# A change to a kernel

A Trainium2 kernel in Tile. Each change is traced through the code before it is run; then its result is given, and at the end why.

## The inputs

From the reference program:

~~~python
D_MODEL = 1024
BATCH = 1
SEQ = 512
DEPTH = 1
EPS = 1e-6
POOL_WINDOWS = (2, 4, 8, 16)
POOL_GROUPS = 4
POOL_WIDTH = D_MODEL // 2
POOL_GROUP_DIM = POOL_WIDTH // POOL_GROUPS
DN_HEADS = 8
DN_HEAD_DIM = 128
DN_WIDTH = DN_HEADS * DN_HEAD_DIM
CONV_WIDTH = 4
CHUNK = 64
PEER_HEADS = 8
N_KEYS = 128
N_EXPERTS = N_KEYS * N_KEYS
PEER_TOPK = 16
PEER_HALF = 128
PEER_QUERY_DIM = 2 * PEER_HALF
PEER_BLOCK = 64
SPLIT_POINTS = (
    POOL_WIDTH,
    POOL_WIDTH + 3 * DN_WIDTH,
    POOL_WIDTH + 4 * DN_WIDTH,
    POOL_WIDTH + 4 * DN_WIDTH + DN_HEADS,
    POOL_WIDTH + 4 * DN_WIDTH + 2 * DN_HEADS,
    POOL_WIDTH + 4 * DN_WIDTH + 2 * DN_HEADS + D_MODEL,
)
IN_COLS = POOL_WIDTH + 4 * DN_WIDTH + 2 * DN_HEADS + 2 * D_MODEL
SSD_HEADS = 16
SSD_HEAD_DIM = 64
SSD_INNER = SSD_HEADS * SSD_HEAD_DIM
SSD_GROUPS = 2
SSD_STATE = 128
SSD_CONV = 4
SSD_SCAN_CHUNK = CHUNK
CONV_DIM = SSD_INNER + 2 * SSD_GROUPS * SSD_STATE
SB_HEADS = 16
SB_HEAD_DIM = 64
SB_BLOCK = 128
def setup_inputs(seed=0):
    out = dict(first_inputs(seed))
    for name, value in second_inputs(seed + 1).items():
        if name != "x":
            out[name + "_2"] = value
    return out
def setup_inputs(seed=0):
    import zlib
    import numpy as np
    out = dict(_drawn_inputs(seed))
    spreads = {}
    factors = {'b_gate_2': 8.0, 'conv_b_2': 3.309}
    for name, (base, spread) in spreads.items():
        noise = np.random.default_rng([zlib.crc32(name.encode()), seed]).standard_normal(out[name].shape)
        drawn = base * np.exp(spread * noise) if base else spread * noise
        out[name] = __import__('jax').numpy.asarray(drawn.astype(out[name].dtype))
    for name, factor in factors.items():
        out[name] = (out[name] * factor).astype(out[name].dtype)
    return out
~~~

## The kernel

This version passes the check below. Parts that the changes do not touch are left out, as marked.

~~~python
from collections import deque
from contextlib import ExitStack
from itertools import zip_longest
import numpy as np
import concourse.bass as bass
import concourse.tile as tile
from concourse import mybir
F32 = mybir.dt.float32
F32R = mybir.dt.float32r
F16 = mybir.dt.float16
BF = mybir.dt.bfloat16
I32 = mybir.dt.int32
U32 = mybir.dt.uint32
AF = mybir.ActivationFunctionType
OP = mybir.AluOpType
# ... lines 16 to 20 left out
S, D = 512, 1024
NT = 4
# ... lines 23 to 32 left out
class Engine:
    def __init__(self, k, i, eng, per_elem):
        self.k, self.i, self.eng, self.per_elem, self.last = k, i, eng, per_elem, []
    def __getattr__(self, name):
        f = getattr(self.eng, name)
# ... lines 38 to 55 left out
                    outs.append(ap.name)
            cost = 0.07 + 0.065 * ("accum_out" in kw) + chained + n * self.per_elem
            self.last = outs
            k.done[self.i] = end = max(k.done[self.i], k.t, start) + cost
            for name in outs:
                k.ready[name] = self.i, end + 0.1
            return f(*args, **kw)
        return call
class Core:
    def __init__(self, k, nc):
        self.nc = nc
        self.vector, self.scalar = Engine(k, 0, nc.vector, 0.00106), Engine(k, 1, nc.scalar, 0.0009)
    def __getattr__(self, name):
        return getattr(self.nc, name)
class K:
    def __init__(self, tc, ctx, a, plan=None):
        self.tc, self.ctx, self.a = tc, ctx, a
# ... lines 73 to 83 stand in the diff
        self.n += 1
        return f"{s}_{self.n}"
    def dump(self, name, ap):
        if name in self.a:
            self.nc.sync.dma_start(out=self.a[name], in_=ap)
    def spawn(self, gen, delay=0.0, slack=1.5):
        task = [gen, self.t + delay, slack]
        self.bg.append(task)
        return task
    def when(self, t):
        while self.t < t and not self.forced:
            yield t - self.t
    def dve(self, lat=0.2):
        return self.when(self.done[0] + lat)
    def act(self, lat=0.2):
        return self.when(self.done[1] + lat)
    def step(self, task):
        try:
            d = next(task[0])
# ... lines 103 to 115 left out
    def drain(self, task):
        nested, self.nest = self.nest, True
        forced, self.forced = self.forced, self.forced or nested
        while task in self.bg:
            if task[1] > self.t and not nested:
                self.t = task[1]
                for o in list(self.bg):
                    if o is not task:
                        while o[1] <= self.t and self.step(o):
                            pass
            if task in self.bg:
                self.step(task)
        self.nest, self.forced = nested, forced
# ... lines 129 to 132 left out
    def mm(self, ps, l, r, **kw):
        n = 1
        for d in r.shape[1:]:
            n *= d
        self.nc.tensor.matmul(ps, l, r, **kw)
        self.t += max(n, 64) * (4 if r.dtype == F32 else 1) / 2400
        self.ready[ps.name] = None, self.t + 0.2
    def tr(self, ps, src, ident):
        self.nc.tensor.transpose(ps, src, ident)
        self.t += 0.11
        self.ready[ps.name] = None, self.t + 0.2
    @staticmethod
    def all(steps):
        for _ in steps:
            pass
    def rsqrt(self, pool, out, v, tag):
        self.all(self.rsqrt_steps(pool, out, v, tag))
# ... lines 150 to 169 left out
    def root_table(self):
        self.nc.scalar.preload_act_table_set("sqrt_and_others")
    def normed(self, v, pairs, two):
# ... lines 173 to 177 left out
        for k, (dst, src) in enumerate(pairs):
            if two and k % 2:
                self.nc.scalar.activation(dst, src, AF.Copy, scale=rs[:, k:k + 1])
# ... lines 181 to 188 left out
    def split(self, src, hi, lo, scale=None):
        nc = self.nc
        if scale is None:
            nc.scalar.copy(hi, src)
            nc.vector.tensor_tensor(lo, src, hi.bitcast(F32), OP.subtract)
        else:
            nc.scalar.activation(hi, src, AF.Copy if isinstance(scale, float) else AF.Identity, scale=scale)
            nc.vector.scalar_tensor_tensor(out=lo, in0=src, scalar=scale, in1=hi.bitcast(F32),
                                           op0=OP.mult, op1=OP.subtract)
    def fetch(self, i):
        if self.plan is None or i in self.fetched or i >= len(self.plan) or not self.raws:
            return
        name, idx = self.plan[i]
# ... lines 202 to 207 left out
    def part(self, i):
        if i in self.parted:
            return
        self.parted.add(i)
        if self.plan is not None:
            if i < len(self.plan):
                self.emit_part(i)
            return
        self.done[1] = max(self.done[1], self.t) + 0.07 + 1024 * self.nc.scalar.per_elem
        if self.l_dve(i):
            self.done[0] = max(self.done[0], self.t, self.done[1] + 0.1) + 0.07 + 1024 * self.nc.vector.per_elem
    def emit_part(self, i):
# ... lines 220 to 227 left out
        eng = self.nc.vector if self.l_dve(i) else self.nc.gpsimd
        low = lambda: eng.tensor_tensor(l, raw, h.bitcast(F32), OP.subtract)
        low() if self.late_low is None else self.late_low.append(low)
        self.parts[i] = (h, l)
        self.fetched[i] = None
        if self.more or any(raw is r for r in self.raw2):
            self.raws.append(raw)
    def ahead(self, part=True):
        if part:
            self.part(self.cur + 1)
        if self.plan is not None:
            for k in range(self.cur + 2, self.cur + 8):
                self.fetch(k)
    def slab(self, name, *idx):
        i = self.cur
        self.cur += 1
        self.rec.append((name, idx))
        assert self.plan is None or self.plan[i] == (name, idx)
        self.part(i)
        if self.plan is None:
            self.plan, self.counting = self.rec, False
            self.emit_part(i)
            self.plan, self.counting = None, True
        h, l = self.parts.pop(i)
        src = self.a[name][idx]
        if len(src.shape) == 3:
            c = src.shape[1]
            return h.rearrange("p (c w) -> p c w", c=c), l.rearrange("p (c w) -> p c w", c=c)
        return h, l
    def mm3(self, ps, terms, mid=None):
        n = 3 * len(terms)
        i = 0
        for (lh, ll, rh, rl) in terms:
            for l, r in ((lh, rh), (lh, rl), (ll, rh)):
                self.mm(ps, l, r, start=(i == 0), stop=(i == n - 1))
# ... lines 263 to 270 stand in the diff
        j = 0
        idxs = list(idxs)
        if self.pending:
            (feat, halves, lag, tag), self.pending = self.pending, None
            first, idxs, j = idxs[:2], idxs[2:], 2
            hl = [self.slab(name, first[0])]
            pss = [self.pmm.tile([128, 512], F32, name=self.nm("pf"), tag=tag[0], bufs=tag[1]) for _ in first]
            lag = (2, lag)
            tok = lambda x, half: x.rearrange("p (n t) -> p n t", n=NT)[:, half[0]:half[1] + 1:half[1] - half[0], :]
            for s in range(16 + lag[1]):
                if s == max(lag[1] - 4, 1):
                    hl.append(self.slab(name, first[1]))
                    self.cur -= 1
                if s == 10 and self.spare:
                    self.part(self.cur + 1)
                if s == 8:
                    self.all(self.prep.pop(0))
                if s < 16:
                    feat(s % 8, halves[s // 8])
                for jj in range(2):
                    k = s - lag[jj]
                    if 0 <= k < 16:
                        h, l = hl[jj]
                        c, half = k % 8, halves[k // 8]
                        for n, (x, y) in enumerate(((l, ah), (h, al), (h, ah))):
                            self.mm(tok(pss[jj], half), x[:, c, :], tok(y[:, c, :], half), start=(k == 0 and n == 0),
                                    stop=(k == 15 and n == 2), skip_group_check=True)
                    if k == 15:
                        self.ahead()
                        self.cur += 1 - jj
                        consume(jj, pss[jj])
                if s and self.prep and next(self.prep[0], self) is self:
                    self.prep.pop(0) if s > 8 else None
            while self.prep:
                self.all(self.prep.pop(0))
# ... lines 306 to 316 left out
    def proj_tok(self, name, i, act, consume, tag=("mm", 2), last=False):
# ... lines 318 to 325 left out
        for hf, t in order:
            if hf not in hl:
                hl[hf] = self.slab(name, i, hf)
                if last and hf:
                    self.cur -= 1
            h, l = hl[hf]
            sl = slice(t * 128, t * 128 + 128)
            for c in range(4):
                lh, ll = ah[:, 4 * hf + c, sl], al[:, 4 * hf + c, sl]
                for n, (x, y) in enumerate(((ll, h), (lh, l), (lh, h))):
                    self.mm(pst[t // per][:, t % per, :], x, y[:, c, :],
                            start=(hf == 0 and c == 0 and n == 0 and t % per == 0),
                            stop=(hf == 1 and c == 3 and n == 2 and t % per == per - 1),
                            skip_group_check=True)
            self.pump()
            if t == NT - 1:
                self.ahead(not last or hf == 0)
                if last and hf == 0:
                    self.cur += 1
            if hf == 1 and t % per == per - 1:
                consume(t + 1 - per, pst[t // per])
    def proj_wide(self, name, i, act, consume, last=False):
# ... lines 348 to 353 left out
        for q, t in order:
            if q not in hl:
                hl[q] = self.slab(name, i, q)
                if last and q == 3:
                    self.cur -= 1
# ... lines 359 to 365 left out
            if t == NT - 1:
                self.ahead(not last or q < 3)
                if last and q == 2:
                    self.cur += 1
            if q == 3:
                consume(t, pst[t])
    def feat(self, src, dh, dl, scale, pool=None):
        def chunk(c, tiles=range(NT)):
            ps = (pool or self.pmm).tile([128, 512], F32, name=self.nm("tp"), tag="tp", bufs=2)
            for t in tiles:
                self.tr(ps[:, t * 128:(t + 1) * 128], src[:, t, c * 128:(c + 1) * 128], self.ident)
            step = tiles[1] - tiles[0]
            ts = lambda x: x.rearrange("p (n t) -> p n t", n=NT)[:, tiles[0]:tiles[-1] + 1:step, :]
            self.split(ts(ps), ts(dh[:, c, :]), ts(dl[:, c, :]), scale(c))
        return chunk
    def silu2(self, dst, ps):
        self.nc.scalar.activation(dst, ps, AF.Tanh, scale=0.5)
        self.nc.vector.scalar_tensor_tensor(out=dst, in0=dst, scalar=1.0, in1=ps, op0=OP.add, op1=OP.mult)
    def softplus(self, pool, out, x, tag):
# ... lines 385 to 395 left out
        nc.scalar.activation(e, ab, AF.Exp, scale=-1.0)
# ... lines 397 to 406 left out
    def consts(self):
        nc, a = self.nc, self.a
        self.ctx.enter_context(self.tc.manual_schedule())
        cp = self.ctx.enter_context(self.tc.tile_pool(name="consts", bufs=1))
        self.cp = cp
        self.ident = cp.tile([128, 128], F32, name="ident")
# ... lines 413 to 418 left out
        self.big = self.ctx.enter_context(self.tc.tile_pool(name="big", bufs=1))
    def more_consts(self):
# ... lines 421 to 432 left out
        nc.vector.tensor_copy(self.identb, self.ident)
        yield
        self.pick = cp.tile([128, 16], F32R, name="pick")
        nc.vector.tensor_tensor(self.pick, self.ident[:, 0:16], self.ident[:, 32:48], OP.add)
        self.fold = cp.tile([128, 16], F32, name="fold")
        nc.vector.tensor_tensor(self.fold, self.ident[:, 0:16], self.ident[:, 16:32], OP.add)
# ... lines 439 to 448 left out
    def block1_(self):
        nc, a, tc = self.nc, self.a, self.tc
        vec = self.vec
        with ExitStack() as ctx:
# ... lines 453 to 461 left out
            def norm(t0):
                for t in (t0, t0 + 1):
                    nc.sync.dma_start(out=x_t[:, t, :], in_=a["x"][t * 128:(t + 1) * 128, :])
                    if t == 0:
                        nc.sync.dma_start(out=self.ident, in_=a["c_ident"])
# ... lines 467 to 482 left out
            self.root_table()
            first, second = norm(0), norm(2)
            next(first)
            nc.sync.dma_start(out=self.vec, in_=a["vec"])
            self.fetch(0)
            next(second)
            self.fetch(1)
            next(first)
            self.late_low = []
            self.part(0)
            self.prep = [second, self.more_consts(), narrow_cols()]
            self.all(first)
            for low in self.late_low:
                low()
            self.late_low = None
# ... lines 498 to 519 left out
            def gate_b(i):
# ... lines 521 to 526 left out
                def put_g(j, ps):
                    nc.scalar.activation(sg, ps, AF.Tanh, scale=0.5)
# ... lines 529 to 532 left out
            self.drain(bg0)
# ... lines 534 to 543 left out
            self.drain(bg1)
# ... lines 545 to 563 left out
            def put_h(i):
                def f(t, ps):
# ... lines 566 to 571 left out
                    if i == 1 and t % 2:
                        pairs = [(hn[:, k, :], h_out[:, k, :]) for k in (t - 1, t)]
                        self.prep = [self.normed(self.mean_eps(ss[:, t - 1:t + 1]), pairs, t == 1)]
                        if t == 1:
                            for _ in range(2):
                                next(self.prep[0])
                    elif i == 1 and t == 2:
                        self.part(self.cur + 1)
                        self.all(self.prep[0])
                return f
            self.root_table()
# ... lines 583 to 586 left out
    def narrow(self, xn, whl, out, bufs):
        xnh, xnl = xn
        ps = self.pmm.tile([128, 512], F32, name=self.nm("pn"), tag="sc", bufs=bufs)
        for c in range(8):
            self.mm(ps[0:32], whl[:, c, :], xnh[:, c, :], start=(c == 0), stop=False, skip_group_check=True)
            self.mm(ps[0:16], whl[:, c, 0:16], xnl[:, c, :], start=False, stop=(c == 7), skip_group_check=True)
# ... lines 593 to 597 left out
    def decay_rates(self, pba, narrow):
# ... lines 599 to 602 left out
        nc.scalar.activation(beta, pba[:, :, 0:8], AF.Exp, scale=-1.0)
# ... lines 604 to 624 left out
        nc.scalar.activation(ng, pg[:, 0, :], AF.Copy, scale=-1.0)
# ... lines 626 to 637 left out
    def conv(self, f, ps, base, nf, out, bias=None):
        nc, vec = self.nc, self.vec
        self.convs = [task for task in self.convs if task in self.bg]
        while len(self.convs) > (1 if len(out.shape) == 2 else 3):
            self.drain(self.convs.pop(0))
        cw = lambda j: vec[:, base + j * nf + f:base + j * nf + f + 1]
        y = self.wk.tile([128, 512], F32, name=self.nm("cy"), tag="cy", bufs=5)
        nc.scalar.activation(y, ps, AF.Identity, scale=cw(3), **({} if bias is None else dict(bias=bias)))
# ... lines 646 to 651 left out
        def silu():
            yield from self.dve(0.1)
            nc.scalar.activation(out, y, AF.Tanh, scale=0.5)
# ... lines 655 to 658 left out
    def pool_in(self, xn):
        nc, a, vec = self.nc, self.a, self.vec
        wk = self.wk
# ... lines 662 to 665 left out
        def pool(gi, xa):
# ... lines 667 to 680 left out
            nc.vector.scalar_tensor_tensor(out=p[:, 16:], in0=s[:, 32:], scalar=1.0 / win, in1=xa[:, 32:],
                                           op0=OP.mult, op1=OP.subtract)
            inv = self.row[:, R_INV + 16 * gi:R_INV + 16 * gi + 16]
            nc.vector.tensor_tensor(p[:, :16], s[:, 16:32], inv, OP.mult)
            nc.vector.tensor_tensor(p[:, :16], p[:, :16], xa[:, 16:32], OP.subtract)
            yield from self.dve(0.3)
            py = self.pmm.tile([128, 512], F32, name=self.nm("py"), tag="tp", bufs=2)
# ... lines 688 to 695 left out
    def pool_up(self, xn, merged, blocks):
        nc, wk = self.nc, self.wk
        yh, yl = self.yhl
        for i in blocks:
            sg = wk.tile([128, 528], F32, name=self.nm("sga"), tag="sg", bufs=4)[:, :512]
            def put_g(j, ps, sg=sg):
                nc.scalar.activation(sg, ps, AF.Tanh, scale=0.5)
# ... lines 703 to 706 left out
            if self.pool_last in self.bg:
                self.drain(self.pool_last)
# ... lines 709 to 727 left out
    def delta_qk(self, gi, g, xn, first, bg):
        nc, wk, sm, dn = self.nc, self.wk, self.sm, self.dn
# ... lines 730 to 733 left out
        def late(hh, j, silu):
            yield from silu
            pk = self.pmm.tile([128, NT, 128], F32, name=self.nm("pk"), tag="tp", bufs=2)
            for n in range(NT):
                self.tr(pk[:, n, :], qk[:, hh, n, j, :], self.ident)
# ... lines 739 to 744 left out
        def norms():
            while len(tasks) < 2 * HG or not self.forced and any(task in self.bg for task in tasks):
                yield 0.4
            for task in tasks:
                if task in self.bg:
                    self.drain(task)
# ... lines 751 to 774 left out
    def delta_v(self, gi, g, xn):
        nc, wk = self.nc, self.wk
        h0 = 4 * gi
        vs = g["vs"]
        def late(hh, vt, silu):
# ... lines 780 to 783 left out
            for n in range(NT):
                self.tr(pv[:, n, :], vt[:, n * 128:(n + 1) * 128], self.ident)
# ... lines 786 to 788 left out
        def putv(hh, ps):
            vt = wk.tile([128, 512], F32, name=self.nm("vt"), tag="cy", bufs=5)
            self.convs.append(self.spawn(late(hh, vt, self.conv(16 + h0 + hh, ps, V_CW, 24, vt))))
        self.proj_feat("w_in_t", range(20 + h0, 24 + h0), xn, putv)
    def delta_bg(self, gi, g, zs):
        nc, wk, sm, dn = self.nc, self.wk, self.sm, self.dn
# ... lines 795 to 833 left out
        W = wk.tile([128, 32, 32], F32, name=self.nm("W"), tag="W")
# ... lines 835 to 844 left out
        for m in range(31):
# ... lines 846 to 850 left out
            nc.vector.tensor_tensor(V[:, :nj, m + 1:], V[:, :nj, m + 1:], tmp, OP.subtract)
# ... lines 852 to 885 left out
        nc.scalar.activation(Uu[0:32, :, 32:64], pz[0:32], AF.Copy, scale=-1.0)
        nc.scalar.activation(Uu[64:96, :, 96:128], pz2[64:96], AF.Copy, scale=-1.0)
# ... lines 888 to 890 left out
        for u8 in range(2):
            us = slice(8 * u8, 8 * u8 + 8)
            pt = self.pmm.tile([64, 8, 64], F32, name=self.nm("pt64"), tag="sc", bufs=4)
            for u in range(8):
                self.tr(pt[:, u, :], Uu[0:64, 8 * u8 + u, 0:64], self.ident[0:64, 0:64])
# ... lines 896 to 908 left out
        for u8 in range(2):
# ... lines 910 to 916 left out
            nc.scalar.activation(Uu[0:64, us, 64:128], pz, AF.Copy, scale=-1.0)
# ... lines 918 to 991 left out
        for hh in range(HG):
            yield from self.when(made[hh])
            ps = self.pmm.tile([128, 512], F32, name=self.nm("tpo"), tag="sc", bufs=4)
            for t in range(NT):
                self.tr(ps[:, t * 128:(t + 1) * 128], vs[:, t, hh, :], self.ident)
# ... lines 997 to 1002 left out
    def peer_(self):
# ... lines 1004 to 1007 left out
        with ExitStack() as ctx:
# ... lines 1009 to 1017 left out
            wf = big.tile([128, D], F32, name="wf", tag="A")
            nc.sync.dma_start(out=wf, in_=a["brow"][:, B_FFN:B_FFN + D].to_broadcast([128, D]))
# ... lines 1020 to 1040 left out
            qs, made, gather = [], [], []
# ... lines 1042 to 1048 left out
            def selects():
                ready = deque()
                for hh in range(H1):
# ... lines 1052 to 1058 left out
                    for t in range(NT):
# ... lines 1060 to 1063 left out
                        if t == 0 and hh % 4 == 3:
                            yield from self.route(0, slice(hh - 3, hh + 1))
                            if hh == 3:
                                gather.append(self.spawn(self.gather(hn), slack=30.0))
                        if t == 2 and len(made) >= 2 * hh + 4 and made[2 * hh + 3] <= self.t:
                            ready.append(scores(hh + 1))
            def put_q(j, ps):
                if j == 0:
                    nc.vector.tensor_tensor(hn[:, 0, :], hn[:, 0, :], wf, OP.mult)
# ... lines 1073 to 1082 left out
            self.l_dve = lambda i: False
            sel = self.spawn(selects())
            self.proj_feat("w_q_t", range(16), (hnh, hnl), put_q)
            def chain():
                while sel in self.bg:
                    yield 1.0
                self.l_dve = lambda i: True
# ... lines 1090 to 1112 left out
            self.drain(routing)
# ... lines 1114 to 1123 left out
            def weigh(act, g):
                b4 = lambda t_: t_.rearrange("p n (b t) -> p b n t", t=32)
                w = wk.tile([128, 2, ND], F32, name=self.nm("wr"), tag="pr", bufs=1)
                whl = wk.tile([128, 2, 2, ND], F32R, name=self.nm("whl"), tag="st", bufs=2)
                nc.vector.tensor_tensor(b4(w), b4(act), g, OP.mult)
                nc.scalar.copy(whl[:, 0], w)
                nc.vector.tensor_tensor(whl[:, 1], w, whl[:, 0].bitcast(F32), OP.subtract)
                return [(whl[:, 0, k], whl[:, 1, k]) for k in range(2)]
            self.nup = 0
            def up(*items, then=None):
                hl = [self.slab("up_t", i) for i, _ in items]
                n = len(items)
                for t in range(3):
                    sl = slice(t * 128, t * 128 + 128)
                    for j, (_, (wh, wl)) in enumerate(items):
                        uh, ul = hl[j]
                        for k, (l, r) in enumerate(((wh, uh), (wh, ul), (wl, uh))):
                            for f in range(2):
                                self.mm(ys[t][:, f, :], l[:, sl], r[:, f * 512:(f + 1) * 512],
# ... lines 1143 to 1149 stand in the diff
                if self.nup == NE - 11:
                    self.more = False
                    self.raws = deque(r for r in self.raws if any(r is b for b in self.raw2))
                self.ahead()
                if self.nup == NE - 3:
# ... lines 1155 to 1161 stand in the diff
                if n0 < NE:
                    stage(load)
                else:
                    load()
                ib += 1
            ctx2.close()
            py = ctx.enter_context(tc.tile_pool(name="pps2", bufs=1, space=PSUM))
            ys = [py.tile([128, 2, 512], F32, name=f"y{t}") for t in range(1, NT)]
            self.pace = (NE * 18 * 512 / 2400 - self.pace2) / (256 - self.ngather)
            def pair(i):
                r = weigh(ar[:, (i // 4) % 2, i % 4:i % 4 + 2, :], gr[:, (i // 4) % 2, :, i % 4:i % 4 + 2, :])
# ... lines 1173 to 1179 stand in the diff
                up(two[0])
                if i == NE - 4:
# ... lines 1182 to 1203 stand in the diff
    def top16(self, *rows):
        nc = self.nc
        for src, tmp, vo, io in rows:
            nc.vector.max(out=vo[:, 0:8], in_=src)
        for src, tmp, vo, io in rows:
            nc.vector.max_index(out=io[:, 0:8], in_max=vo[:, 0:8], in_values=src)
        for src, tmp, vo, io in rows:
            nc.vector.match_replace(out=tmp, in_to_replace=vo[:, 0:8], in_values=src, imm_value=-3e38)
        for src, tmp, vo, io in rows:
            nc.vector.max(out=vo[:, 8:16], in_=tmp)
        for src, tmp, vo, io in rows:
            nc.vector.max_index(out=io[:, 8:16], in_max=vo[:, 8:16], in_values=tmp)
    def route(self, t, hs=slice(0, H1)):
        nc, wk = self.nc, self.wk
        W = lambda n, shp, dt=F32, b=1: wk.tile(shp, dt, name=self.nm(n), tag=n, bufs=b)
        nh = hs.stop - hs.start
# ... lines 1220 to 1232 left out
        nc.vector.tensor_tensor(flat(dz), flat(z)[:, :, 2:34], flat(z)[:, :, 0:32], OP.subtract)
# ... lines 1234 to 1246 left out
        nc.vector.tensor_tensor(gate, tv, tv[:, :, 0:1].to_broadcast(s8), OP.subtract)
# ... lines 1248 to 1289 left out
    def gates(self, t, Gd):
        nc, wk = self.nc, self.wk
        i12, gate = self.eidg
        W = lambda n, shp, dt=F32, b=1: wk.tile(shp, dt, name=self.nm(n), tag=n, bufs=b)
        yield from self.dve()
        ps = self.ptp.tile([128, 4, 128], F32, name=self.nm("pt3"), tag="tp", bufs=2)
        self.tr(ps[:, 0, :], i12[:, 0], self.ident)
        self.tr(ps[:, 1, :], i12[:, 1], self.ident)
        self.tr(ps[:, 2, :], gate.rearrange("p h k -> p (h k)"), self.ident)
        TI, TG = (W(n, [128, 64, 2, 2], F16) for n in ("TI", "TG"))
        part = lambda t_: t_.rearrange("p k (a b) -> p k a b", b=2)
        nc.scalar.copy(TI.rearrange("p a k b -> p k a b"), part(ps[:, 0:2]))
        hi, lo = TG[:, :, 0], TG[:, :, 1]
        g = ps[:, 2].rearrange("p (a b) -> p a b", b=2)
        nc.scalar.activation(hi, g, AF.Copy, scale=GS)
        yield 2.0
        nc.vector.scalar_tensor_tensor(out=lo, in0=g, scalar=GS, in1=hi, op0=OP.mult, op1=OP.subtract)
        def finish(b, s, stg, oh, o1):
            ps = self.ptp.tile([128, 8, 128], F32, name=self.nm("pg8"), tag="gb", bufs=2)
            for q in range(8):
                for k in range(2):
                    self.mm(ps[:, q], oh[:, q // 2, 1, q % 2::2], o1[:, q // 2, k, q % 2::2], start=(k == 0), stop=(k == 1))
            nc.scalar.activation(stg[:, :, 8 * s:8 * s + 8].rearrange("p i t -> p t i"), ps, AF.Copy, scale=1 / GS)
# ... lines 1313 to 1317 left out
        for b in range(4):
            stg = self.big.tile([128, 128, 32], F32, name=self.nm("stg"), tag="DH"[b % 2])
            for s in range(4):
                x, begin = 16 * b + 4 * s, self.t
                col = lambda t_: t_[:, x:x + 4].rearrange("p a k b -> p (a k) b")[:, :, None, :].to_broadcast(shp)
                oh = W("oh0", [128, 4, 2, 128], F32, 2).bitcast(F16)
                o1 = W("o12", [128, 4, 2, 128], F32, 2).bitcast(F16)
                flat = lambda t_: t_.rearrange("p a k (i b) -> p (a k) i b", b=2)
                nc.vector.tensor_tensor(flat(oh), iota, col(TI), OP.is_equal)
                nc.vector.tensor_tensor(flat(o1), oh[:, :, 0:1].to_broadcast([128, 4, 2, 256]), col(TG), OP.mult)
                yield from self.dve()
                finish(b, s, stg, oh, o1)
                yield from self.when(begin + self.gpace)
    def gather(self, hn):
        nc, a, wk = self.nc, self.a, self.wk
# ... lines 1333 to 1357 left out
        for n, (kind, s) in enumerate(items):
# ... lines 1359 to 1371 left out
            yield self.pace
# ... lines 1373 to 1380 left out
    def decay_rows(self, gr, gw, nh, bufs):
        nc = self.nc
        ps = self.pmm.tile([128, 512], F32, name=self.nm("pgr"), tag="sc", bufs=bufs)
# ... lines 1384 to 1386 left out
        nc.vector.tensor_tensor(gr[32:32 + nh], ps[32:32 + nh], gr[32:32 + nh].bitcast(F32), OP.subtract)
    def decay(self, pd, gr, nh, col, nb, out):
        nc = self.nc
        self.mm(pd, self.identb, self.mnegb[:, None, :].to_broadcast([128, NT, 128]),
                start=True, stop=False, skip_group_check=True)
        self.mm(pd, self.pick[:, col:col + 1].to_broadcast([128, 128]),
                gr.rearrange("p (n i) -> p n i", n=NT), start=False, stop=True, skip_group_check=True)
# ... lines 1394 to 1398 left out
    def block2_(self):
# ... lines 1400 to 1402 left out
        TK = lambda n, tag, dt=F32: big.tile([128, NT, D], dt, name=n, tag=tag)
        with ExitStack() as ctx:
# ... lines 1405 to 1408 left out
            xn = x2h, x2l = B8("x2h", "F", F32R), B8("x2l", "G", F32R)
            self.pending = self.feat(self.xs, x2h, x2l, lambda c: vec[:, V_NPRE + c:V_NPRE + c + 1]), ((1, 2), (0, 3)), 6, ("sc", 2)
            self.x2 = self.h
            self.spawn(self.block_input())
            self.wdt = wk.tile([128, 8, 32], F32R, name="ws2hl", tag="wshl")
            self.bc = wk.tile([128, 4, 512], F32, name="bc", tag="bc")
            self.bt = wk.tile([128, 2, NT, 128], F32, name="bt", tag="bt")
            third = big.tile([128, 2, 1024], F32R, name="third", tag="C")
            self.spare = third[:, 0], third[:, 1]
            zt, yt, vt, og = TK("zt", "A"), TK("yt", "B"), TK("v2t", "H"), B8("og", "D")
            late = None
            def turn(src, dst, copy, silu):
                yield from silu
                pt = self.pmm.tile([128, NT, 128], F32, name=self.nm("ptb"), tag="tp", bufs=2)
                for n in range(NT):
                    self.tr(pt[:, n, :], src[:, n * 128:(n + 1) * 128], self.ident)
# ... lines 1425 to 1430 stand in the diff
                    silu = turn(self.bc[:, j, :], self.bt[:, j], nc.scalar.copy, silu)
                self.convs.append(self.spawn(silu))
            self.proj_feat("w_in2_t", range(8, 12), xn, put_bc)
            self.scan_rates(xn)
            xt = TK("xt", "C")
            def put_xs(f, ps):
                nonlocal late
                y = wk.tile([128, 512], F32, name=self.nm("xsf"), tag="cy", bufs=5)
                silu = self.conv(f, ps, V_CW2, 12, y, bias=vec[:, V_CB2 + f:V_CB2 + f + 1])
                late = self.spawn(turn(y, xt[:, :, f * 128:(f + 1) * 128], nc.vector.tensor_copy, silu))
                self.convs.append(late)
            self.proj_feat("w_in2_t", range(0, 8), xn, put_xs)
            scan = self.spawn(self.scan(xt, yt, late))
            for i in range(4):
                self.proj_tok("w_z2_t", i, xn,
                              lambda t, ps, i=i: self.silu2(zt[:, t:t + 2, i * 256:i * 256 + 256], ps),
                              tag=("mm" if i else "sd", 2))
            for i in range(4):
                self.proj_tok("w_v2_t", i, xn,
                              lambda t, ps, i=i: nc.scalar.copy(vt[:, t:t + 2, i * 256:i * 256 + 256], ps))
            yf = {}
            norm = self.spawn(self.scan_norm(scan, yt, zt, yf, B8))
            self.proj_feat("w_in2_t", range(28, 36), xn, lambda j, ps: self.silu2(og[:, j, :], ps))
            sgs = [self.gate2(xn, 36 + i, i) for i in range(4)]
            self.drain(norm)
# ... lines 1456 to 1460 left out
                               nc.vector.scalar_tensor_tensor(out=merged[:, i, :], in0=sgs[i], scalar=1.0, in1=ps,
                                                              op0=OP.add, op1=OP.mult))
            self.dump("d_m1", merged)
        with ExitStack() as ctx:
            wk = self.wk = ctx.enter_context(tc.tile_pool(name="bwk", bufs=1))
            self.pmm = ctx.enter_context(tc.tile_pool(name="bps", bufs=1, space=PSUM))
            oh, ol = B8("oh2", "C", F32R), B8("ol2", "A", F32R)
            self.trilr = wk.tile([128, 128], F32R, name="trilr")
            nc.vector.scalar_tensor_tensor(out=self.trilr, in0=self.triu, scalar=-1.0, in1=self.ones, op0=OP.add,
                                           op1=OP.mult)
            nc.vector.tensor_tensor(self.trilr, self.trilr.bitcast(F32), self.ident, OP.subtract)
            self.nonesr = wk.tile([128, 128], F32R, name="nonesr")
            nc.vector.tensor_scalar(self.nonesr, self.ones, -1.0, None, op0=OP.mult)
            nc.scalar.preload_act_table_set("natural_log_exp_and_others")
            self.qk = {}
            lanes = [self.stick(s_, vt, og, oh, ol) for s_ in range(2)]
            klow = [wk.tile([128, 512], F32R, name=f"klow{s_}") for s_ in range(2)]
            for s_ in range(2):
                nc.vector.memset(klow[s_][64 - 64 * s_:128 - 64 * s_].bitcast(F32), 0.0)
            go = lambda s_: next(lanes[s_], None)
            def qk_slab(f, which, mid):
                def put(j, ps):
                    scale = (0.125, 1.0)[which]
                    T = lambda n, b=1: wk.tile([128, 512], F32R, name=self.nm(n), tag=f"{n}{which}", bufs=b)
                    hl, lo = (T("qa"), T("qb", 2 - which)), klow if which else [T("ql")] * 2
                    half = (slice(0, 64), slice(64, 128))
                    for s_ in range(2):
                        nc.scalar.activation(hl[s_][half[s_]], ps[half[s_]], AF.Copy, scale=scale)
                        if which:
                            nc.scalar.dma_start(out=hl[s_][half[1 - s_]].bitcast(F32), in_=hl[s_][half[s_]].bitcast(F32))
                    def rest():
                        for s_ in range(2):
                            nc.vector.scalar_tensor_tensor(out=lo[s_][half[s_]], in0=ps[half[s_]], scalar=scale,
                                                           in1=hl[s_][half[s_]].bitcast(F32), op0=OP.mult, op1=OP.subtract)
                        if not which:
                            for s_ in range(2):
                                nc.sync.dma_start(out=hl[s_][half[1 - s_]].bitcast(F32), in_=lo[s_][half[s_]].bitcast(F32))
                    self.rest = rest
                    self.qk[f, which] = hl, lo
# ... lines 1500 to 1510 left out
            for f in range(9):
                def mid0():
                    if f < 8:
                        go(0)
                    if f:
                        go(1)
                    if f < 8:
                        go(0)
                def mid1():
                    go(1)
                    go(0)
                    go(1)
                if f:
                    go(0)
                    if f < 8:
                        self.rest()
                filler(f + 1, 0, mid0)
                if f:
                    go(1)
                if f < 7:
# ... lines 1531 to 1536 stand in the diff
            self.dump("d_oh", oh.bitcast(F32))
            mh, ml = B8("m2h", "D", F32R), B8("m2l", "H", F32R)
            while len(sgs) < NG:
                sgs.append(self.gate2(xn, 44 + len(sgs), 8 + len(sgs)))
            for i in range(8):
                if i >= NG:
                    sgs.append(self.gate2(xn, 44 + i, 8 + i))
                def put_y(j, ps, i=i):
                    sg = sgs[i]
                    nc.vector.scalar_tensor_tensor(out=sg, in0=sg, scalar=1.0, in1=ps, op0=OP.add, op1=OP.mult)
                    nc.vector.tensor_tensor(merged[:, i, :], merged[:, i, :], sg, OP.add)
                    self.split(merged[:, i, :], mh[:, i, :], ml[:, i, :], 0.5)
                self.proj_feat("w_sb_t", [i], (oh, ol), put_y)
        with ExitStack() as ctx:
            wk = self.wk = ctx.enter_context(tc.tile_pool(name="cwk", bufs=1))
            self.pmm = ctx.enter_context(tc.tile_pool(name="cps", bufs=1, space=PSUM))
# ... lines 1553 to 1558 left out
            self.root_table()
# ... lines 1560 to 1573 left out
            def finish_after(t):
                if t == 1:
                    self.all(norms(0, 2))
                    finish(0)
                elif t == 2:
                    self.all(norms(2, 1))
                    finish(1)
                elif t == 3:
                    last = norms(3, 1)
                    next(last)
                    finish(2)
                    self.all(last)
                    finish(3, 2)
            def put_o(i):
                def f(t, ps):
                    sl = slice(i * 512, i * 512 + 512)
                    nc.scalar.activation(junk, ps, AF.Square, accum_out=ss[:, t, i:i + 1])
                    nc.vector.tensor_tensor(out[:, t, sl], ps, wpost[:, sl], OP.mult)
                    if i == 1:
                        finish_after(t)
# ... lines 1594 to 1601 stand in the diff
            self.nc.vector.scalar_tensor_tensor(out=self.xs[:, t, :], in0=v, scalar=1.0, in1=v, op0=OP.mult, op1=OP.mult,
                                                accum_out=acc)
        else:
            self.nc.scalar.activation(self.xs[:, t, :], v, AF.Square, accum_out=acc)
    def last_norms(self):
        self.square(1, 3)
        yield
        yield
        yield from self.norm_pair(0, 3)
    def norm_pair(self, t, u):
        nc = self.nc
        ss, v1 = self.ss2[:, :, t:u + 1:u - t], self.v1[:, t:u + 1:u - t]
        v = self.cp.tile([128, 2], F32, name=self.nm("me"), tag="me2", bufs=2)
        nc.vector.tensor_scalar(v1, ss[:, 0], 1.0 / D, EPS, op0=OP.mult, op1=OP.add)
        nc.vector.tensor_scalar(v, ss[:, 1], 1.0 / D, None, op0=OP.mult)
        nc.vector.scalar_tensor_tensor(out=v, in0=v1, scalar=EPS, in1=v, op0=OP.mult, op1=OP.add)
# ... lines 1618 to 1624 stand in the diff
            yield 2.0
    def scan_rates(self, xn):
        nc, a, sm, wk = self.nc, self.a, self.sm, self.wk
        pdt = self.pmm.tile([128, NT, 16], F32, name="pdt", tag="sc", bufs=2)
        narrow = self.narrow(xn, self.wdt, pdt, 2)
        sh = [128, NT, 16]
        T = lambda n, dt=F32: sm.tile(sh, dt, name=n)
        r = self.sr = {n: T(n) for n in ("dt", "ncs", "ecs", "egl", "dtd")}
        def rates():
            yield from narrow
            yield 0.8
            tb = T("tb2")
            rowb = lambda c: self.row[:, None, c:c + 16].to_broadcast(sh)
            nc.vector.tensor_tensor(tb, pdt, rowb(R_DTB2), OP.add)
            self.softplus(sm, r["dt"], tb, "sp2")
            ea = sm.tile([128, 16], F32, name="ea2")
            nc.scalar.activation(ea, self.row[:, R_AL2:R_AL2 + 16], AF.Exp)
# ... lines 1642 to 1653 left out
            nc.scalar.activation(r["ncs"], pg[:, 0, :], AF.Copy, scale=-1.0)
# ... lines 1655 to 1664 left out
        nc, wk, r, bc, bt = self.nc, self.wk, self.sr, self.bc, self.bt
# ... lines 1666 to 1761 left out
    def gate2(self, xn, slab, col, mid=None, fn=AF.Tanh):
        sg = self.wk.tile([128, 512], F32, name=self.nm("sg2"), tag="sg", bufs=4)
        self.proj_feat("w_in2_t", [slab], xn, lambda j, ps: self.nc.scalar.activation(
            sg, ps, fn, scale=0.5, bias=self.hbg[:, col:col + 1]), mid=mid)
        return sg
    def stick(self, s_, vt, og, oh, ol):
        nc, wk = self.nc, self.wk
        ds = slice(64 * s_, 64 * s_ + 64)
        seg = [(0, 512), (512, 384), (1024, 256), (896, 128)]
        parts = [slice(0, 512), slice(512, 1280)]
        W = lambda n, dt=F32: wk.tile([128, 1280], dt, name=self.nm(n), tag=n, bufs=1)
        for f in range(8):
            q, (k, kl) = self.qk[f, 0][0][s_], self.qk[f, 1]
            k, kl = k[s_], kl[s_]
            ps = self.pmm.tile([128, 3, 512], F32, name=self.nm("psb"), tag=f"sb{s_}", bufs=1)
            ps = ps.rearrange("p b c -> p (b c)")
            for kb in range(NT):
                c, n = seg[kb]
                self.mm(ps[:, c:c + 128], self.identb, self.msb, start=(kb != 3), stop=False, skip_group_check=True)
            for kb in range(NT):
                c, n = seg[kb]
                ks = slice(kb * 128, kb * 128 + 128)
                self.mm(ps[:, c:c + n], k[:, ks], q[:, kb * 128:512], start=False, stop=False, skip_group_check=True)
                self.mm(ps[:, c:c + n], kl[:, ks], q[:, kb * 128:512], start=False, stop=False, skip_group_check=True)
# ... lines 1786 to 1790 left out
                nc.scalar.activation(e[:, p], e[:, p], AF.Ln, bias=1.0)
            hi, lo = W("sbh", F32R), W("sbl", F32R)
            for p in parts:
                nc.vector.tensor_tensor(e[:, p], e[:, p], ps[:, p], OP.max)
                nc.vector.tensor_copy(hi[:, p], e[:, p])
                nc.vector.tensor_tensor(lo[:, p], e[:, p], hi[:, p].bitcast(F32), OP.subtract)
                if p is parts[0]:
                    yield
            yield
            for t_ in (hi, lo):
                for kb in range(NT):
                    c, n = seg[kb]
                    for kk in range(kb, NT):
                        cc, nn = seg[kk]
                        self.mm(ps[:, c + n - nn:c + n], self.trilr if kk == kb else self.nonesr, t_[:, cc:cc + nn],
                                start=False, stop=(kk == NT - 1 and t_ is lo), skip_group_check=True)
            e = W("sbw")
# ... lines 1808 to 1822 stand in the diff
        self.block1()
        self.peer()
        self.block2()
def tile_cols(w, width=128):
    k, n = w.shape
    return np.ascontiguousarray(w.reshape(k // 128, 128, n // width, width).transpose(2, 1, 0, 3))
def tile_tok(w):
    k, n = w.shape
    return np.ascontiguousarray(w.reshape(2, 4, 128, n // 256, 256).transpose(3, 0, 2, 1, 4))
def tile_wide(w):
    k, n = w.shape
    return np.ascontiguousarray(w.reshape(4, 2, 128, n // 512, 512).transpose(3, 0, 2, 1, 4))
def layout(inp):
    g = {k: np.asarray(v) for k, v in inp.items()}
    f32 = np.float32
    o = {}
    o["x"] = g["x"].reshape(S, D)
# ... lines 1840 to 1888 left out
def emit(nc, a, run, plan=None, wrap=None):
    with tile.TileContext(nc) as tc:
        with ExitStack() as ctx:
            k = K(tc, ctx, a, plan)
# ... lines 1893 to 1895 left out
            return k.rec
# ... lines 1897 to 1906 left out
def program(arrays, outs, run, wrap=None):
    nc = new_core()
    plan = emit(nc, tensors(nc, arrays, outs), run)
    nc = new_core()
    emit(nc, tensors(nc, arrays, outs), run, plan, wrap)
# ... lines 1912 to 1918 left out
~~~

## The check

Each version is built for the chip and then run in the instruction-level simulator with its race detector on. The run must end, and the outputs must be finite and agree with the reference within bounds. A version can fail by a data race, a semaphore race, a deadlock, NaN or inf, wrong values, a read of memory that it has not written, or a refusal by the build. The simulator fills memory that was never written with NaN and refuses most reads of bytes that still belong to an earlier tile. Tile gives a tile its slot at its first write; tiles of one tag take their slots in the order in which the code first writes them, while other ready work may be reordered; a deadlock over slots is found when the kernel is built. The race detector takes semaphore waits and drains, with what follows from them, as order. Queue order serves between TensorE's matmuls and transposes, except in the row-tile case below; on another engine it does not order a compute instruction's write after an earlier compute instruction's read, whatever the distance. It also counts as data races, when nothing orders them, two engines on one PSUM bank and 32-partition quadrant, reads included; two matmuls from different row tiles of one tiling mode into one bank and quadrant; and two Pool instructions in which different Q7 cores both read or both write the same 16 partitions, the cores being counted from each operand's start partition. A wait on an engine's compute instruction covers its earlier compute instructions. Most reads of SBUF or PSUM bytes last written under another tensor's name are refused, padding included.

## Change 1, to the kernel above

~~~diff
--- before.py
+++ after.py
@@ -73,11 +73,11 @@
         self.done, self.ready, self.counting, self.forced = [0.0, 0.0], {}, True, False
         self.nc = Core(self, tc.nc)
         self.n = 0
-        self.plan, self.rec, self.late_low = plan, [], None
+        self.plan, self.rec, self.late_low, self.turned = plan, [], None, None
         self.fetched, self.parts, self.parted, self.cur = {}, {}, set(), 0
         self.t, self.bg, self.nest = 0.0, [], False
         self.pending, self.prep, self.convs = None, [], []
-        self.pace, self.pace2, self.gpace = 4.2, 1.0, 4.0
+        self.pace, self.pace2, self.gpace = 4.2, 3.0, 4.0
         self.rpace, self.space, self.routed = 3.4, 2.2, 0
         self.l_dve, self.spare = (lambda i: True), None
     def nm(self, s):
@@ -263,8 +263,14 @@
                 i += 1
             if i % 6 == 0:
                 self.pump()
+            if i == 6:
+                self.turn_values()
             if mid and i == n // 2:
                 mid()
+    def turn_values(self):
+        if self.turned:
+            self.turned()
+            self.turned = None
     def proj_feat(self, name, idxs, act, consume, bufs=2, mid=None):
         ah, al = act
         chunk = lambda x, c: x[c] if isinstance(x, list) else x[:, c, :]
@@ -1143,7 +1149,7 @@
                                         start=(self.nup == 0 and k == 0), stop=(self.nup + j == NE - 1 and k == 2))
                         self.pump()
                         if t == 2 and j < n - 1:
-                            self.part(self.cur + 1)
+                            then(t, j)
                     if then:
                         then(t)
                 self.nup += n
@@ -1155,7 +1161,6 @@
                     assert not any(r is x for r in self.fetched.values() for x in xraw + hraw)
                     self.wf = xraw[0]
                     nc.sync.dma_start(out=self.wf, in_=a["brow"][:, B_FIN:B_FIN + D].to_broadcast([128, D]))
-                    self.l_dve = lambda i: False
             ib = 0
             while n0 < NE or ib < 2:
                 load = (lambda: load_s(ib)) if ib < 2 else None
@@ -1173,7 +1178,6 @@
                 if i % 4 == 2:
                     load_s(i // 4 + 2)
                 return [(i + k, r[k]) for k in range(2)]
-            self.root_table()
             pend = pair(0)
             for i in range(0, NE - 2, 2):
                 two, pend = pend, pair(i + 2)
@@ -1182,22 +1186,32 @@
                     self.spare = [hnh[:, 2 * k:2 * k + 2, :].rearrange("p c t -> p (c t)") for k in range(2)]
                     self.part(self.cur + 2)
                 up(two[1])
+            self.drain(gather[0])
+            self.root_table()
+            self.late_low = []
             self.part(self.cur + 2)
-            self.drain(gather[0])
             self.hw = big.tile([128, NT, D], F32, name="hw", tag="D")
             self.xs = big.tile([128, NT, D], F32, name="xs", tag="A")
-            self.weigh_tile(0, nc.gpsimd)
-            self.square(0, 0)
-            def add(t):
+            def add(t, j=None):
+                if j == 0:
+                    self.all(self.norm_pair(1, 2))
+                    self.part(self.cur + 1)
+                    self.weigh_tile(0)
+                    self.square(0, 0)
+                    self.square(1, 0)
+                if j is not None:
+                    return
                 h2 = h[:, t + 1, :].rearrange("p (f d) -> p f d", f=2)
                 nc.vector.tensor_tensor(h2, h2, ys[t], OP.add)
-                self.weigh_tile(t + 1, nc.gpsimd if t == 2 else nc.vector)
+                self.weigh_tile(t + 1)
                 self.square(0, t + 1)
                 if t < 2:
                     self.square(1, t + 1)
-                else:
-                    self.square(1, 0)
-                    self.all(self.norm_pair(1, 2))
+                if t == 1:
+                    for low in self.late_low:
+                        low()
+                    self.late_low = None
+                if t == 2:
                     self.prep = [self.last_norms()]
             up(*pend, then=add)
             self.dump("d_hy", h)
@@ -1425,6 +1439,7 @@
                 copy(dst, pt)
             def put_bc(j, ps):
                 if j == 1:
+                    self.l_dve = lambda i: False
                     self.split(ws, self.wdt[:, :, 0:16], self.wdt[:, :, 16:32])
                 silu = self.conv(8 + j, ps, V_CW2, 12, self.bc[:, j, :], bias=vec[:, V_CB2 + 8 + j:V_CB2 + 9 + j])
                 if j < 2:
@@ -1531,6 +1546,7 @@
                     self.rest()
                 if f < 8:
                     filler(f + 1, 1, mid1)
+            self.turn_values()
             NG = 4
             for sg in sgs:
                 nc.scalar.activation(sg, sg, AF.Tanh)
@@ -1594,8 +1610,8 @@
                 return f
             for i in range(2):
                 self.proj_wide("w_out_t", i, (mh, ml), put_o(i), last=(i == 1))
-    def weigh_tile(self, t, eng=None):
-        (eng or self.nc.vector).tensor_tensor(self.hw[:, t, :], self.h[:, t, :], self.wf, OP.mult)
+    def weigh_tile(self, t):
+        self.nc.vector.tensor_tensor(self.hw[:, t, :], self.h[:, t, :], self.wf, OP.mult)
     def square(self, k, t, vector=False):
         v, acc = (self.h, self.hw)[k][:, t, :], self.ss2[:, k, t:t + 1]
         if vector:
@@ -1618,7 +1634,7 @@
         yield from self.normed(v, [(self.xs[:, k, :], self.hw[:, k, :]) for k in (t, u)], t == 1)
     def block_input(self):
         r1 = self.sm.tile([128, NT], F32, name="r1")
-        yield 14.0
+        yield 60.0
         self.rsqrt(self.sm, r1, self.v1, "rt4")
         for t in range(NT):
             self.nc.vector.tensor_scalar(self.h[:, t, :], self.hw[:, t, :], r1[:, t:t + 1], None, op0=OP.mult)
@@ -1808,15 +1824,26 @@
             for p in parts:
                 nc.scalar.activation(e[:, p], ps[:, p], AF.Exp)
             yield
-            for kb in range(NT):
-                c, n = seg[kb]
-                self.mm(ps[:, kb * 128:512], vt[:, kb, f * 128:f * 128 + 128], e[:, c:c + n],
-                        start=(kb == 0), stop=(kb == NT - 1), skip_group_check=True)
-            nc.vector.tensor_tensor(og[ds, f, :], og[ds, f, :], ps[ds, 0:512], OP.mult)
+            h = 2 * f + s_
+            o = ps[:, 1280:1536].rearrange("p (n d) -> p n d", n=NT)
+            for qb in range(NT):
+                for kb in range(qb + 1):
+                    c = seg[kb][0] + (qb - kb) * 128
+                    self.mm(o[:, qb, :], e[:, c:c + 128], vt[:, kb, h * 64:h * 64 + 64],
+                            start=(qb == 0), stop=(kb == qb), skip_group_check=True)
+            if not s_:
+                self.otok = wk.tile([128, NT, 128], F32, name=self.nm("otok"), tag="otok", bufs=1)
+            ot = self.otok
+            nc.vector.tensor_copy(ot[:, :, ds], o)
             if s_:
-                nc.scalar.activation(oh[:, f, :], og[:, f, :], AF.Copy, scale=0.5)
-                nc.vector.scalar_tensor_tensor(out=ol[:, f, :], in0=og[:, f, :], scalar=0.5, in1=oh[:, f, :].bitcast(F32),
-                                               op0=OP.mult, op1=OP.subtract)
+                def turned(f=f, ps=ps, ot=ot):
+                    for n in range(NT):
+                        self.tr(ps[:, n * 128:n * 128 + 128], ot[:, n, :], self.ident)
+                    nc.vector.tensor_tensor(og[:, f, :], og[:, f, :], ps[:, 0:512], OP.mult)
+                    nc.scalar.activation(oh[:, f, :], og[:, f, :], AF.Copy, scale=0.5)
+                    nc.vector.scalar_tensor_tensor(out=ol[:, f, :], in0=og[:, f, :], scalar=0.5,
+                                                   in1=oh[:, f, :].bitcast(F32), op0=OP.mult, op1=OP.subtract)
+                self.turned = turned
             yield
     def main(self):
         self.consts()
~~~

### Trace

1. The diff, hunk by hunk.
 - `turned` is initialised; `pace2` goes from 1.0 to 3.0.
 - `mm3` calls `turn_values()` at i == 6.
 - `up` calls `then(t, j)` at t == 2, j == 0 in place of `self.part(self.cur + 1)`.
 - `l_dve = False` moves from the end of the ups to `put_bc` j == 1.
 - `root_table()` moves behind `self.drain(gather[0])`. `late_low = []` precedes `part(cur + 2)`, and the lows are flushed in `add(1)`.
 - Tile 0's weighing and squares, and `norm_pair(1, 2)`, move to t == 2, j == 0. All `weigh_tile` calls go to VectorE.
 - `turn_values()` is also called after the f loop.
 - `block_input` waits 60 rather than 14.
 - `stick` forms its output as tokens x 64 in PSUM columns 1280:1536, copies to new tag `otok` (128 x 4 x 128 F32, 2048 bytes per partition, bufs 1), and later transposes into bank 0 of `ps`.

2. Are the indices of the new value product right? `seg` puts kb = 0 at 0..511, kb = 1 at 512..895, kb = 3 at 896..1023, kb = 2 at 1024..1279, each starting with query block kb. `c = seg[kb][0] + (qb - kb) * 128`: (0,0) gives 0; (qb 2, kb 1) gives 640; (3,2) gives 1152; (3,3) gives 896. The product is `e.T @ vt`, queries on partitions and 64 features of head 2f+s_ in columns. The old code used the whole segment `e[:, c:c + n]` as moving operand and kept rows `ds` of features f*128.., which are the same features. The indices match.

3. Accumulation bits. `o` is columns 1280..1535, all in bank 2 (1024..1535). `start=(qb == 0)` is true once, at (0,0). By the Trainium skill's PSUM page it clears the whole bank's bits, so the first product of qb = 1, 2, 3 overwrites and later ones add. Columns 1024..1279 lose their bits, but only stale scores are there. Next f starts banks 0, 1 and 2 afresh with `start=(kb != 3)`. Sums are right.

4. Does a matmul at (0,0) collide with ScalarE? It reads `e[:, 0:128]`, written by the first exp, while the second exp reads `ps[:, 512:1280]`, banks 1 and 2. The value path alone does not order the two. Tile serialises same-bank pairs of two engines within one tensor, and `ps` is one tensor, so the matmul into bank 2 waits for that exp. VectorE's `tensor_copy(ot[:, :, ds], o)` reads bank 2 under the same tracking.

5. Operands. The copy has [128, 4, 64] on both sides, PSUM to SBUF, F32. The transposes take F32 `ot[:, n, :]` and F32 `ident`, and write 128 columns of bank 0. `og * ps[:, 0:512]` has one PSUM input. Block n goes to columns n*128.., with features on partitions, which is og's layout.

6. Lane schedule. Printed yields per f are four: after part 0, after part 1, after exp, at the end. Call the steps A, B, C, D. Lane 0 at f = 0: A and B in `mid0`, C in `mid1`, D at the head of iteration 1. Lane 1: A and B in `mid1`, C in the next `mid0`, D at `go(1)` after filler 0. Middle iterations give each lane four steps, consistent with four yields. So D0(f), then D1(f), and `self.otok` is set before lane 1 reads it.

7. Is `turned` run before lane 1 reuses its slot? D1(f) sets it before `filler(f + 1, 1, mid1)`. In that `mm3`, with 8 terms n = 24, `turn_values` runs at i = 6 and `mid` at 12. A1(f+1), which writes the next `psb` of tag `sb1`, comes in `mid`, thus later. D0(f+1), which writes the next `otok`, comes at the following iteration's head. Whether the filler reaches `mm3` is left out, though it takes `mid`, which `mm3` serves. Last trip: f = 8 gives D0(7), C1(7), D1(7), then the explicit `turn_values()`. That comes before `mh` takes tag D from `og` and before `oh` is read. Both lanes' halves of `otok` are written before the transpose.

8. `late_low` in the second pass: can a fetch overwrite `raw` before the deferred low reads it? `emit_part` appends `raw` to `raws` at once. Between `part(cur + 2)` and the flush in `add(1)` come two `slab` calls whose parts exist already (one through `ahead`, one through the NE-4 branch), matmuls and `add(0)`. `ahead()`, the fetcher, is behind the whole t loop. No fetch is printed in between. The deferred slab is block 2's first, read only after the ups. It holds.

9. `late_low` in the recording pass, plan None. There `slab` calls `emit_part(i)` itself, with `late_low == []` at `up(*pend)`. Both lows are then deferred past matmuls at t = 0 and 1 that read `l`. In block 1 the list was emptied before any slab, so this is new. That core is dropped and replaced by `nc = new_core()`, so its numbers are never checked. Whether tracing or building such a read is refused depends on `l`'s allocation in left-out lines. This stays an open risk and not a finding.

10. End of the ups. t = 0 does tile 1 with both squares; t = 1 does tile 2 with both squares, then the flush; t = 2, j = 0 runs `norm_pair(1, 2)`, whose four sums exist. `part(cur + 1)` has the same cur as before and `late_low` is None. Then tile 0: `h[:, 0]` is complete after `drain(gather[0])`. `square` overwrites only `xs[:, 0]`. `add(2)` handles tile 3, and `last_norms` takes square(1, 3) and pair (0, 3). `then(t, j)` needs n = 2, which among the printed calls only `up(*pend, then=add)` has. `wf` is loaded at NE-3, before its first use.

11. `block_input` at 60: it reads `hw` (tag D) and must be emitted before `og` (tag D) is first written. A feature slab is 24*512/2400 = 5.1 units. Slabs 8..11 and 0..7 take about 61; z and v take about 41 each. `og` starts near 140, so 60 is early enough.

12. `l_dve` only switches VectorE and GpSimd for SBUF operands, legal on both. `root_table` still precedes the norms. `pace2` changes spacing only, and the gather is drained. `otok` adds 2 KiB to `bwk`; the total cannot be formed from the printed lines.

13. Weighing. No certain fault was found. The riskiest new access is `turned` writing bank 0 of lane 1's `ps`, closed by `if i == 6` ahead of `i == n // 2`. Remaining doubts are the recording pass with deferred lows and 2 KiB of space, both of which would show as a build refusal. The forecast is a pass.

Verdict before the run: it passes the check (chance of passing: 70 in 100).

### Result

The version passed the check. It also gave the right result on a Trainium2 chip.

## Why change 1 passed

A near version deadlocked:

~~~text
DeadlockException: Deadlock detected!
Tile psb_2060_18570 (needed by I-18571, InstMatmult from kernel.py::137) is waiting for a slot of tag 'sb1' of pool 'bps' (bufs=1); all of that tag's slots are held by psb_2038_18368.
If the tiles on a line above must be live at the same time, raise bufs= for their tag or give some of them another tag.
  line 1941, in kernel: nc = program(arrays, {"out": (S, D)}, K.main)
  line 1934, in program: plan = emit(nc, tensors(nc, arrays, outs), run)
  line 1915, in emit: with tile.TileContext(nc) as tc:
~~~

From that version to this one:

~~~diff
--- before.py
+++ after.py
@@ -74,5 +74,5 @@
         self.nc = Core(self, tc.nc)
         self.n = 0
-        self.plan, self.rec, self.late_low = plan, [], None
+        self.plan, self.rec, self.late_low, self.turned = plan, [], None, None
         self.fetched, self.parts, self.parted, self.cur = {}, {}, set(), 0
         self.t, self.bg, self.nest = 0.0, [], False
@@ -264,6 +264,12 @@
             if i % 6 == 0:
                 self.pump()
+            if i == 6:
+                self.turn_values()
             if mid and i == n // 2:
                 mid()
+    def turn_values(self):
+        if self.turned:
+            self.turned()
+            self.turned = None
     def proj_feat(self, name, idxs, act, consume, bufs=2, mid=None):
         ah, al = act
@@ -1487,10 +1493,5 @@
             for s_ in range(2):
                 nc.vector.memset(klow[s_][64 - 64 * s_:128 - 64 * s_].bitcast(F32), 0.0)
-            self.turned = None
-            def go(s_):
-                todo, self.turned = self.turned, None
-                next(lanes[s_], None)
-                if todo:
-                    todo()
+            go = lambda s_: next(lanes[s_], None)
             def qk_slab(f, which, mid):
                 def put(j, ps):
@@ -1546,4 +1547,5 @@
                 if f < 8:
                     filler(f + 1, 1, mid1)
+            self.turn_values()
             NG = 4
             for sg in sgs:
~~~

The weak place is `tag=f"sb{s_}", bufs=1`. The deferred `turned` still writes and reads the old `ps`, so it must be emitted before lane 1 first writes its next `psb`.

In the near version, `go` took `todo`, ran `next(lanes[s_], None)` and only then called `todo()`. After lane 1 finished pair f, the next call was the first `go(1)` in `mid1`. That step wrote the next `psb` before the transposes into the old one. The first write needs the only slot, and the slot's release needs transposes that come later on the same TensorE queue. The message names this pair of tiles: `psb_2060_18570`, needed by the matmul I-18571, waits for 'sb1', held by `psb_2038_18368`. That the late transposes are what kept it held is read from the code.

Here `if i == 6: self.turn_values()` stands ahead of `if mid and i == n // 2`, which is 12 for eight terms. All uses of the old tile therefore precede the new tile's first write. The deciding rule, one slot and release after the last use where `manual_schedule()` keeps TensorE's instructions in the written order, comes from the message, the code and Tile's slot rule.

The call after the loop serves pair 7, which has no later filler. The near `go` had no later call for it in the printed lines, so `oh[:, 7, :]` would have stayed unwritten (not run).

The trace in hindsight. The forecast was right. Step 7 decided it: it placed the turn at 6, the `mid` at 12, and named the `psb` slot of tag `sb1` and the last trip. Recounting gives four lane steps per pair, `seg` offsets 640 and 1152, 2048 bytes for `otok`, and about 143 units before `og`, against "near 140".

Step 7 rested on the left-out `filler` body, and step 12 on an unformed space total. Step 9 left the recording pass open. The pass settles both doubts: that pass builds with its deferred lows, and `otok` fits. The near message arose at `plan = emit(...)`, so slot deadlocks are found in the recording pass too. The chip result agrees.

To carry over. When work on a PSUM tile of a `bufs=1` tag is deferred into a closure, check that every route emits the closure before the next tile of that tag is first written, and that the last trip, with no later caller, still runs it.
